# A change to a kernel

A Trainium2 kernel in raw Bass. Each change is traced through the code before it is run; then its result is given, and at the end why.

## The inputs

From the reference program:

~~~python
D_MODEL = 1024
BATCH = 1
SEQ = 256
DEPTH = 1
CHUNK = 64
Q_BLOCK = 128
DA_HEADS = 8
DA_HEAD_DIM = 64
SB_HEADS = 16
SB_HEAD_DIM = 64
DA_QK = DA_HEADS * DA_HEAD_DIM
DA_V = DA_HEADS * 2 * DA_HEAD_DIM
SB_W = SB_HEADS * SB_HEAD_DIM
IN_SIZES = (DA_QK, DA_QK, DA_QK, DA_QK, DA_V, SB_W, SB_W, SB_W, D_MODEL, D_MODEL)
IN_COLS = sum(IN_SIZES)
N_EXPERTS = 32
TOP_K = 4
D_EXPERT = D_MODEL
SWIGLU_LIMIT = 7.0
SWIGLU_ALPHA = 1.702
EXPERT_BLOCK = 256
EPS = 1e-6
kernel_name = "hybrid_diffattn_stickbreak_moe_adaln"
_drawn_inputs = setup_inputs
def setup_inputs(seed: int = 0) -> dict:
    key = jax.random.key(seed)
    ks = jax.random.split(key, 24)
    f32 = jnp.float32
    D, E, F = D_MODEL, N_EXPERTS, D_EXPERT
    nrm = lambda k, shape, s: jax.random.normal(k, shape, f32) * s
    return {
        "x": nrm(ks[0], (BATCH, SEQ, D), 1.0),
        "c": nrm(ks[1], (BATCH, D), 1.0),
        "w_ada": nrm(ks[2], (DEPTH, D, 6 * D), 0.5 * D ** -0.5),
        "b_ada": nrm(ks[3], (DEPTH, 6 * D), 0.02),
        "norm1_g": 1.0 + nrm(ks[4], (DEPTH, D), 0.02),
        "w_in": nrm(ks[5], (DEPTH, D, IN_COLS), D ** -0.5),
        "lam_q1": nrm(ks[6], (DEPTH, DA_HEAD_DIM), 0.1),
        "lam_k1": nrm(ks[7], (DEPTH, DA_HEAD_DIM), 0.1),
        "lam_q2": nrm(ks[8], (DEPTH, DA_HEAD_DIM), 0.1),
        "lam_k2": nrm(ks[9], (DEPTH, DA_HEAD_DIM), 0.1),
        "subln_g": 1.0 + nrm(ks[10], (DEPTH, 2 * DA_HEAD_DIM), 0.02),
        "w_pa": nrm(ks[11], (DEPTH, DA_V, D), DA_V ** -0.5),
        "w_pb": nrm(ks[12], (DEPTH, SB_W, D), SB_W ** -0.5),
        "w_o": nrm(ks[13], (DEPTH, D, D), D ** -0.5),
        "norm2_g": 1.0 + nrm(ks[14], (DEPTH, D), 0.02),
        "router_w": nrm(ks[15], (DEPTH, D, E), D ** -0.5),
        "router_b": nrm(ks[16], (DEPTH, E), 0.01),
        "w_gu": nrm(ks[17], (DEPTH, E, D, 2 * F), D ** -0.5),
        "b_gu": nrm(ks[18], (DEPTH, E, 2 * F), 0.02),
        "w_down": nrm(ks[19], (DEPTH, E, F, D), F ** -0.5),
        "b_down": nrm(ks[20], (DEPTH, E, D), 0.02),
        "final_g": 1.0 + nrm(ks[21], (D,), 0.02),
    }
def setup_inputs(seed=0):
    import zlib
    import numpy as np
    out = dict(_drawn_inputs(seed))
    spreads = {}
    factors = {'norm1_g': 3.512,
     'lam_q1': 4.032,
     'lam_k2': 8.0,
     'subln_g': 10.862,
     'b_gu': 8.0,
     'b_down': 34.804,
     'final_g': 20.578,
     'norm2_g': 3.26,
     'router_b': 4.493}
    for name, (base, spread) in spreads.items():
        noise = np.random.default_rng([zlib.crc32(name.encode()), seed]).standard_normal(out[name].shape)
        drawn = base * np.exp(spread * noise) if base else spread * noise
        out[name] = __import__('jax').numpy.asarray(drawn.astype(out[name].dtype))
    for name, factor in factors.items():
        out[name] = (out[name] * factor).astype(out[name].dtype)
    return out
~~~

## The kernel

This version passes the check below. Parts that the changes do not touch are left out, as marked.

~~~python
import math
from contextlib import ExitStack
import concourse.bass as bass
import numpy as np
from concourse import mybir
F32 = mybir.dt.float32
I32 = mybir.dt.int32
ALU = mybir.AluOpType
ACT = mybir.ActivationFunctionType
AX = mybir.AxisListType
P = 128
D = 1024
T = 256
KT = D // P
TT = T // P
DH = 64
DAH, SBH = 8, 16
CHUNKMASK = 64
NE, TOPK = 32, 4
EPS = 1e-6
LAM_INIT = 0.8 - 0.6 * math.exp(-0.3 * 0)
FAR = 1e30
LIMIT, ALPHA = 7.0, 1.702
CW = 512
ADA = 12
# ... lines 26 to 32 stand in the diff
VALUES = (4, 5, 10, 11)
CAP = 64
FCAP = 32
FURTHER_BLOCKS = (T - CAP) // FCAP
PAIRS = NE // 2
# ... lines 38 to 42 left out
        self.engine, self.sem, self.base, self.steps = engine, sem, 0, 0
    def then(self, instruction):
        instruction.then_inc(self.sem, 1)
        self.steps += 1
        self.engine.wait_ge(self.sem, self.base + self.steps)
    def start_at(self, base):
        self.base, self.steps = base, 0
def build(nc, x, c, w_ada, b_ada, norm1_g, w_in, lam_q1, lam_k1, lam_q2, lam_k2, subln_g, w_pa, w_pb, w_o,
          norm2_g, router_w, router_b, w_gu, b_gu, w_down, b_down, final_g, out):
    ctx = ExitStack()
    with ctx:
        def sb(name, shape, dt=F32):
            return ctx.enter_context(nc.sbuf_tensor(name, shape, dt))
        def sem(name):
            return ctx.enter_context(nc.semaphore(name))
        gu_ring = sb("gu_ring", [P, 16, 2048])
        down_ring = sb("down_ring", [P, 4, 2048])
        qkT = down_ring[:, :, :].rearrange("p s n -> p (s n)").rearrange("p (i b t) -> p i b t", i=2, b=16)
        v_sb = gu_ring[:, 8:10, :].rearrange("p i (t n) -> p i t n", t=TT)
        hT = gu_ring[:, 10, :].rearrange("p (k t) -> p k t", k=KT)
        g1b = gu_ring[:, 10, 0:D]
        g1diag = gu_ring[:, 10, D:2 * D].rearrange("p (k n) -> p k n", k=KT)
        gateT = gu_ring[:, 12:14, :].rearrange("p i (k t) -> p i k t", k=KT)
        oaT = gu_ring[:, 14, :].rearrange("p (k t) -> p k t", k=KT)
        obT = gu_ring[:, 15, :].rearrange("p (k t) -> p k t", k=KT)
        da_w = gu_ring[:, 15, 0:768].rearrange("p (b n) -> p b n", b=2)
        da_wT = gu_ring[:, 15, 768:1536].rearrange("p (b n) -> p b n", b=2)
        mergedT = gu_ring[:, 11, :].rearrange("p (k t) -> p k t", k=KT)
# ... lines 71 to 76 stand in the diff
            at[0] += n
            assert at[0] <= 5120
            return scratch[:, at[0] - n:at[0]]
        da_s = part(4 * 384).rearrange("p (b m n) -> p b m n", b=2, m=2)
        sb_q = part(2 * 384).rearrange("p (b n) -> p b n", b=2)
        rows = (scratch[:, at[0]:at[0] + CW], scratch[:, at[0] - 768:at[0] - 768 + CW], scratch[:, 0:CW])
        ada_sum = scratch[:, at[0]:at[0] + ADA_COLS]
        second_sum = scratch[:, at[0] + 2 * CW:at[0] + 4 * CW]
# ... lines 85 to 107 left out
        before = sb("before", [P, P])
# ... lines 109 to 116 left out
        bgu = sb("bgu", [P, NE, 16])
# ... lines 118 to 143 left out
        bank = [ctx.enter_context(nc.psum_tensor(f"bank{n}", [P, 512], F32)) for n in range(8)]
# ... lines 145 to 155 left out
        filled = sem("filled")
# ... lines 157 to 169 left out
        vec_ready = sem("vec_ready")
        lam_done = sem("lam_done")
        lam_exp = sem("lam_exp")
        sq_done = sem("sq_done")
        ms_ready = sem("ms_ready")
        root_ready = sem("root_ready")
        xn_ready = sem("xn_ready")
# ... lines 177 to 182 stand in the diff
        exp_ready = sem("exp_ready")
        w_ready = sem("w_ready")
        wT_done = sem("wT_done")
        wT_ready = sem("wT_ready")
# ... lines 187 to 221 left out
        bgu_done = sem("bgu_done")
# ... lines 223 to 266 left out
        def group_chunk(group, h):
            return gu_ring[:, group_slots(group)[h], :].rearrange("p (k n) -> p k n", n=CW)
        def wait_group(eng, group, h):
            chunk = 2 * group + h
            eng.wait_ge(slot_in[group_slots(group)[h]], (chunk // 8 + 1) * 16)
# ... lines 272 to 295 left out
        EMPTIED_HT = KT
        block = ctx.enter_context(nc.Block())
        @block.sync
        def _(sp):
            def load_gu(expert, half, j):
                first = 8 * half + 2 * j
                sp.dma_start(gu_ring[:, first:first + 2, :].rearrange("p r n -> p (r n)"),
                             w_gu[0, bass.ds(expert, 1), j * 2 * P:(j + 1) * 2 * P, :]
                             .rearrange("a (p r) n -> p (a r n)", r=2)).then_inc(slot_in[first], 16)
# ... lines 305 to 314 left out
            for a in range(2):
                for kt in range(KT):
                    if (a, kt) == (0, 2):
                        for rows_, src in ((slice(R_C, R_N1), c[0, :].rearrange("(r f) -> r f", f=P)),
# ... lines 319 to 322 left out
                            sp.dma_start(xn[rows_, 0, 0:P], src).then_inc(small_in, 16)
                    sp.dma_start(ada_chunk(kt, a), w_ada[0, kt * P:(kt + 1) * P, 0:ADA_COLS]
                                 .rearrange("p (q n) -> p q n", q=2)[:, :, a * CW:(a + 1) * CW]).then_inc((ada_in, ada_late)[a][kt], 16)
                for n in range(2):
                    load_group_chunk(n, a)
            for n, (w, g) in enumerate(GROUPS):
                if n < 2:
                    continue
                if n == len(GROUPS) - 1:
                    sp.wait_ge(sbpv_done, SBH)
                    for half in range(2):
                        sp.dma_start(y_sb[64 * half:64 * half + NE, :], b_down[0, :, half * 512:(half + 1) * 512]
# ... lines 335 to 337 left out
                    load_gu(1, 1, 0)
                if n >= 4:
                    former = GROUPS[n - 4]
                    if former[0] == "ada":
# ... lines 342 to 347 stand in the diff
                                 router_w[0, :, :].rearrange("(j p r) e -> p j (r e)", p=P, r=2)).then_inc(router_in, 16)
                    sp.dma_start(rb_sb[:], router_b[0:1, :]).then_inc(router_in, 16)
                for h in range(2):
                    slot = group_slots(n)[h]
                    if w == "ada":
                        kt, cols = 2 * (g % 4) + h, slice(g // 4 * ADA_COLS, (g // 4 + 1) * ADA_COLS)
                        sp.dma_start(gu_ring[:, slot, :], w_ada[0, kt * P:(kt + 1) * P, cols]).then_inc(slot_in[slot], 16)
                    else:
                        load_group_chunk(n, h)
            for j in range(4):
                if j == 2:
                    sp.wait_ge(merged_ready, 4)
                    for pair in (2, 3):
                        load_gu(1, 1, pair)
                if j < 3:
                    sp.wait_ge(filled, 2 * (len(FILL) - 3 + j))
                else:
                    sp.wait_ge(mixed_done, 4)
                load_gu(0, 0, j)
            sp.wait_ge(x1_ready, 4)
            sp.wait_ge(g2b_done, 1)
# ... lines 369 to 372 left out
            def load_gu_pair(item, half, j):
                if j == 0:
                    passes_made = sp.value_load(passes[0:1, 2, bass.ds(item - 1, 1)], min_val=1, max_val=T * TOPK // FCAP + 1)
                sp.wait_ge(gu_used, item * 8 + (2 * j - 14))
                if j == 0:
                    sp.wait_ge(f_gu_done, passes_made)
                load_gu(item, half, j)
            def load_down_half(item, a):
                sp.wait_ge(down_used, item * 2 + (a - 1))
# ... lines 382 to 385 left out
            sp.wait_ge(passes_ready, 1)
# ... lines 387 to 408 left out
            sp.wait_ge(down_used, 2 * NE - 1)
            sp.dma_start(fgb, final_g.partition_broadcast(P)).then_inc(fg_in, 16)
            for tt in range(TT):
                sp.wait_ge(out_ready, tt + 1)
                sp.dma_start(out[0, tt * P:(tt + 1) * P, :], xres[:, tt, :]).then_inc(out_done, 16)
            sp.wait_ge(out_done, 16 * TT)
# ... lines 415 to 444 left out
        def _(act):
            own = Order(act, act_own)
            A = nc.scalar.activation
            for row, a, b in ((R_LQ, lam_q1, lam_q2), (R_LK, lam_k1, lam_k2)):
                act.dma_start(xn[row:row + 1, 0, 0:DH], a[0:1, :]).then_inc(small_in, 16)
                act.dma_start(xn[row:row + 1, 0, DH:P], b[0:1, :]).then_inc(small_in, 16)
# ... lines 451 to 456 left out
            for tt in range(TT):
                A(hT[:, 4 * tt:4 * tt + 4, :], xres[:, tt, :].rearrange("p (k t) -> p k t", k=4), ACT.Square,
                  accum_out=stat[:, tt:tt + 1]).then_inc(sq_done, 1)
            act.wait_ge(ms_ready, 1)
            A(stat[:, 4:6], stat[:, 2:4], ACT.Sqrt).then_inc(root_ready, 1)
            act.wait_ge(lam_done, 1)
            for n in range(2):
                A(lam[:, n:n + 1], bank[(7, 4)[n]][:, 256:257], ACT.Exp).then_inc(lam_exp, 1)
            def copy_rows(part_):
                act.wait_ge(ada_summed, part_)
                A(rows[part_], bank[5][:, :], ACT.Copy).then_inc(rows_ready, 1)
            act.wait_ge(ada_first, 1)
            A(rows[0][:, 0:T], bank[5][:, 0:T], ACT.Copy).then_inc(rows_ready, 1)
            act.wait_ge(xT_done, 4)
            for kt in range(KT):
                if kt % 4 == 0:
# ... lines 473 to 479 stand in the diff
                if g >= 12:
# ... lines 481 to 488 stand in the diff
                A(dst, src, function, scale=scale).then_inc(emptied, 1)
            def differential(s):
                if s < DAH:
                    m = s % 2
                    for i in range(2):
                        for t in range(TT):
                            act.wait_ge(max_ready, 4 * s + 2 * i + t + 1)
                            span = slice(0, 128) if t == 0 else slice(128, 384)
                            A(da_s[:, i, m, span], da_s[:, i, m, span], ACT.Exp,
                              bias=smax[:, i, 2 * m + t:2 * m + t + 1],
                              accum_out=ssum[:, i, 2 * m + t:2 * m + t + 1]).then_inc(exp_ready, 1)
                if s >= 3:
# ... lines 501 to 504 left out
                    A(da_wT[:, h % 2, :], bank[6][:, 0:384], ACT.Copy).then_inc(wT_ready, 1)
# ... lines 506 to 515 left out
            A(osq[:], osq[:], ACT.Sqrt).then_inc(root_ready, 1)
            nc.scalar.preload_act_table(ACT.Sigmoid)
            def keep_and_stop(h):
# ... lines 519 to 522 left out
                A(sb_q[:, h % 2, :], z, ACT.Sigmoid, scale=-1.0).then_inc(beta_ready, 1)
                if h >= 3:
                    act.wait_ge(sbaT_done, h - 2)
                A(sb_s[:, h % 3, :], z, ACT.Sigmoid).then_inc(sigma_ready, 1)
            def turned(h):
# ... lines 528 to 530 left out
                A(sb_a[:, h % 3, :], bank[2 + h % 4][:, 0:384], ACT.Copy).then_inc(sbaT_ready, 1)
            for s in range(24):
                if s % 2 == 1 and s < 16:
                    empty(12 + s // 4, (s // 2) % 2, turn_gate(s // 2))
                elif s % 2 == 1:
                    half, h = (s - 16) // 4, (s // 2) % 2
                    act.wait_ge(filled, 2 * FILL["pa", half] + h + 1)
                    b = 4 * half + 2 * h
                    A(mergedT[:, b:b + 2, :].rearrange("p k t -> p (k t)"), bank[turn_pa(s // 2 - 8) % 2][:, :], ACT.Copy
                      ).then_inc(emptied, 1)
                if s in (7, 9, 11, 13):
                    n = (s - 7) // 2
                    act.wait_ge(oaT_done, n + 1)
                    A(oaT[:, 2 * n:2 * n + 2, :].rearrange("p k t -> p (k t)"), bank[turn_oaT(n) % 2][:, :], ACT.Copy,
                      scale=nsub[:, 0:1]).then_inc(emptied, 1)
                if s == 19:
                    for n in range(2):
                        act.wait_ge(g1b_done, n + 1)
                        A(g1b[:, n * 512:(n + 1) * 512], bank[turn_g1b(n) % 2][:, :], ACT.Copy).then_inc(emptied, 1)
# ... lines 550 to 556 left out
            A(g2b, bank[TURN_G2B % 2][:, :], ACT.Copy).then_inc(emptied, 1)
            for tt in range(TT):
# ... lines 559 to 562 left out
                A(xn[:, tt, :], xres[:, tt, :], ACT.Square, accum_out=stat[:, tt:tt + 1]).then_inc(sq_done, 1)
                act.wait_ge(ms_ready, 3 + tt)
                A(stat[:, 4 + tt:5 + tt], stat[:, 2 + tt:3 + tt], ACT.Sqrt).then_inc(root_ready, 1)
            for tt in range(TT):
                act.wait_ge(top_ready, tt + 1)
                A(r_b[:, tt, :], lg[:, tt, :], ACT.Exp, bias=small[:, tt:tt + 1]).then_inc(gexp_ready, 1)
            def copy_back(item):
                act.wait_ge(back_done, item + 2)
                A(back[:], bank[5][:, 0:T], ACT.Copy).then_inc(back_ready, 1)
# ... lines 572 to 580 left out
            def expert(item):
                count = further_count(act, item)
                act.wait_ge(g_done, item + 1)
                A(in_blocks(g_raw), by_fours(bank[0][:, :]), ACT.Copy).then_inc(raw_ready, 1)
                act.wait_ge(gmin_ready, item + 1)
                A(sig, g_sb, ACT.Sigmoid, scale=ALPHA).then_inc(sig_ready, 1)
                act.wait_ge(gu_used, item * 8 + 8)
                A(in_blocks(u_raw), by_fours(bank[1][:, :]), ACT.Copy).then_inc(raw_ready, 1)
# ... lines 589 to 591 left out
            def further(b, k):
                act.wait_ge(f_taken, k + 1)
                A(in_blocks(f_x), bank[4][:, 0:2 * P].rearrange("s (p r) -> s r p", r=2), ACT.Copy).then_inc(f_xraw, 1)
                act.wait_ge(f_back_done, k + 1)
                A(f_back, bank[5][:, 0:T], ACT.Copy).then_inc(f_back_ready, 1)
                act.wait_ge(f_gu_done, k + 2)
                A(in_blocks(g_raw), by_fours(bank[0][:, :]), ACT.Copy).then_inc(f_raw, 1)
                act.wait_ge(f_gmin, k + 1)
                A(sig[:, :, :, 0:FCAP], g_sb[:, :, :, 0:FCAP], ACT.Sigmoid, scale=ALPHA).then_inc(f_sig, 1)
# ... lines 601 to 607 left out
            def final_root(tt):
                act.wait_ge(ms_ready, 5 + tt)
                A(stat[:, 4 + tt:5 + tt], stat[:, 2 + tt:3 + tt], ACT.Sqrt, scale=1.0 / D).then_inc(root_ready, 1)
# ... lines 611 to 619 left out
        def _(dve):
            own = Order(dve, dve_own)
            V = nc.vector
            def root_mean(n, tiles_done):
                dve.wait_ge(sq_done, 2 * tiles_done)
                V.tensor_scalar(stat[:, 2:4], stat[:, 0:2], 1.0 / D, EPS, ALU.mult, ALU.add).then_inc(ms_ready, 1)
# ... lines 626 to 628 left out
            V.tensor_copy(vec[:], bank[7][:, 0:R_END]).then_inc(vec_ready, 1)
            dve.wait_ge(vec_ready, 1)
            V.tensor_tensor(lam[:, 3:4], vec[:, R_LQ:R_LQ + 1], vec[:, R_LK:R_LK + 1], ALU.mult).then_inc(vec_ready, 1)
            V.tensor_scalar(nsub[:], vec[:, R_SUB:R_SUB + 1], 1.0 - LAM_INIT, None, ALU.mult).then_inc(vec_ready, 1)
# ... lines 633 to 637 left out
            V.tensor_copy(c_cols, vec[:, R_C:R_C + KT].unsqueeze(2).to_broadcast([P, KT, 32])).then_inc(vec_ready, 1)
# ... lines 639 to 645 left out
            own.then(V.tensor_tensor(lam[:, 2:3], lam[:, 1:2], lam[:, 0:1], ALU.subtract))
            own.then(V.tensor_scalar(lam[:, 2:3], lam[:, 2:3], -LAM_INIT, None, ALU.add))
# ... lines 648 to 651 left out
            def first_norm(a):
# ... lines 653 to 655 left out
                own.then(V.tensor_tensor(of(mod[:, 0:16]), of(bank[7][:, 0:16]), of(vec[:, R_ADA:R_ADA + 16]), ALU.add))
                V.scalar_tensor_tensor(a1[:, 4 * a:4 * a + 4], mod[:, M_SC1 + 4 * a:M_SC1 + 4 * a + 4], 1.0,
                                       vec[:, R_N1 + 4 * a:R_N1 + 4 * a + 4], op0=ALU.add, op1=ALU.mult).then_inc(mod_ready, 1)
            first_norm(0)
            summed = second_sum.rearrange("p (q n) -> p q n", q=2)
            for kt in range(KT):
                dve.wait_ge(ada_late[kt], 16)
                c_col = vec[:, R_C + kt:R_C + kt + 1]
                if kt == 0:
                    last = V.tensor_scalar(summed, ada_chunk(kt, 1), c_col, None, ALU.mult)
                else:
                    dve.wait_ge(ada_second, kt)
# ... lines 668 to 676 stand in the diff
                for h in range(2):
                    kt, group = 2 * (g % 4) + h, POS["ada", g]
                    wait_group(dve, group, h)
                    chunk, c_col = gu_ring[:, group_slots(group)[h], :], vec[:, R_C + kt:R_C + kt + 1]
                    if kt == 0:
                        last = V.tensor_scalar(ada_sum, chunk, c_col, None, ALU.mult)
                    else:
# ... lines 684 to 691 stand in the diff
                own.then(V.reciprocal(srec[:, b, :], ssum[:, b, :]))
                own.then(V.tensor_scalar(srec[:, b, 2:4], srec[:, b, 2:4], lam[:, 2:3], None, ALU.mult))
                for t in range(TT):
                    V.tensor_scalar(da_s[:, b, 0, SPAN[t]], da_s[:, b, 0, SPAN[t]], srec[:, b, t:t + 1], None,
# ... lines 696 to 700 left out
                for t in range(TT):
                    last = V.scalar_tensor_tensor(da_w[:, b, SPAN[t]], da_s[:, b, 1, SPAN[t]],
                                                  srec[:, b, 2 + t:3 + t], da_s[:, b, 0, SPAN[t]],
                                                  op0=ALU.mult, op1=ALU.add)
# ... lines 705 to 708 left out
            for s in range(DAH + 4):
# ... lines 710 to 713 left out
                if s < DAH:
                    m = s % 2
                    for i in range(2):
# ... lines 717 to 719 left out
                        V.scalar_tensor_tensor(da_s[:, i, m, :], dist[:], -(2.0 ** (-8.0 * (s - m + i + 1) / DAH)),
                                               bank[2 + i][:, 0:384], op0=ALU.mult, op1=ALU.add
# ... lines 722 to 726 left out
                if s >= 4:
                    h = s - 4
                    dve.wait_ge(pv_done, h + 1)
                    V.tensor_copy(oa[:, :, h * P:(h + 1) * P],
# ... lines 731 to 736 stand in the diff
            dve.wait_ge(xT_done, 4)
            own.then(V.tensor_tensor(sqv, oav, oav, ALU.mult))
            own.then(V.tensor_reduce(osq[:], sqv, AX.X, ALU.add))
            V.tensor_scalar(osq[:], osq[:], 1.0 / (2 * DH), EPS, ALU.mult, ALU.add).then_inc(ms_ready, 1)
# ... lines 741 to 751 left out
            for pair in range(SBH // 2 + 2):
# ... lines 753 to 757 left out
                if pair == 0:
                    dve.wait_ge(cols_done, ADA_PARTS + 1)
                    own.then(V.tensor_tensor(mod[:, 16:48], bank[7][:, 16:48], vec[:, R_ADA + 16:R_ADA + 48], ALU.add))
                    V.scalar_tensor_tensor(a2[:], mod[:, M_SC2:M_SC2 + 8], 1.0, vec[:, R_N2:R_N2 + 8],
                                           op0=ALU.add, op1=ALU.mult).then_inc(mod_ready, 1)
                if pair == SBH // 2:
                    dve.wait_ge(filled, 2 * FILL["in", 15] + 2)
# ... lines 765 to 767 left out
                if pair >= 2:
                    dve.wait_ge(sbpv_done, 2 * pair - 2)
                    V.tensor_copy(obT[:, pair - 2, :], bank[6 + pair % 2][:, 0:T]).then_inc(obT_ready, 1)
# ... lines 771 to 781 left out
            dve.wait_ge(emptied, EMPTIED_HT + turn_gate(7) + 1)
            for half in range(2):
                dve.wait_ge(emptied, EMPTIED_HT + turn_pa(2 * half + 1) + 1)
                own.then(V.tensor_tensor(mergedT[:, 4 * half:4 * half + 4, :], mergedT[:, 4 * half:4 * half + 4, :],
                                         gateT[:, 0, 4 * half:4 * half + 4, :], ALU.mult))
            for n in range(4):
                blk = slice(2 * n, 2 * n + 2)
                dst = mergedT[:, blk, :].rearrange("p k t -> p (k t)")
                dve.wait_ge(filled, 2 * FILL["pb", 0] + n + 1)
                own.then(V.tensor_tensor(tmp[:, n % 2, :], bank[2 + n][:, :],
                                         gateT[:, 1, blk, :].rearrange("p k t -> p (k t)"), ALU.mult))
                V.tensor_tensor(dst, dst, tmp[:, n % 2, :], ALU.add).then_inc(merged_ready, 1)
# ... lines 794 to 796 left out
            V.tensor_tensor(shift[:], shift[:], bank[1][:, KT * NE:(KT + 1) * NE], ALU.add).then_inc(shift_ready, 1)
            dve.wait_ge(shift_ready, 1)
            def route(tt):
# ... lines 800 to 812 left out
                V.tensor_tensor(sel[:, tt, :], sel[:, tt, :], r_a[:, tt, :], ALU.add).then_inc(sel_ready, 1)
                dve.wait_ge(sel_ready, tt + 1)
            def add_mixed(n):
                tt, cols = n // 2, slice((n % 2) * 512, (n % 2 + 1) * 512)
# ... lines 817 to 820 left out
                V.tensor_tensor(xres[:, tt, cols], xres[:, tt, cols], tmp[:, n % 2, :], ALU.add).then_inc(x1_ready, 1)
# ... lines 822 to 884 left out
            def add_given(item):
                for n in range(4):
                    tt, half = n // 2, n % 2
                    cols = slice(half * 512, (half + 1) * 512)
# ... lines 889 to 934 left out
            def further(expert, b, k):
# ... lines 936 to 963 left out
                for n in range(4):
                    tt, half = n // 2, n % 2
                    cols = slice(half * 512, (half + 1) * 512)
                    dve.wait_ge(f_given, k * 4 + (n + 1))
                    V.tensor_tensor(xres[:, tt, cols], xres[:, tt, cols], bank[n][:, :], ALU.add).then_inc(f_added, 1)
# ... lines 969 to 981 left out
            for tt in range(TT):
                dve.wait_ge(sq_done, 6 + 2 * tt)
                V.scalar_tensor_tensor(stat[:, 2 + tt:3 + tt], osq[:, 2 * tt:2 * tt + 1], D * EPS, osq[:, 2 * tt + 1:2 * tt + 2],
                                       op0=ALU.add, op1=ALU.add).then_inc(ms_ready, 1)
# ... lines 986 to 991 left out
        def _(pe):
            M = nc.tensor.matmul
# ... lines 994 to 1000 left out
            pe.wait_ge(vec_ready, 2)
# ... lines 1002 to 1005 left out
            def ada_products(kt, chunk):
                for q in range(4):
                    last = M(bank[5][32 * q:32 * q + 32, 0:T], c_cols[:, kt, :], chunk[:, q // 2, q % 2 * T:(q % 2 + 1) * T],
                             start=kt == 0, stop=kt == KT - 1, skip_group_check=True)
                return last
# ... lines 1011 to 1017 left out
            def ada_columns(part_):
                pe.wait_ge(rows_ready, part_ + 1)
                for q in (0, 2):
                    in_pairs = 4 * part_ + q in (M_SH2 // 4, M_SC2 // 4)
                    for blk in range(4):
                        cols = slice(16 * part_ + 4 * q + blk, 16 * part_ + 4 * q + blk + 5, 4)
                        first = 2 * P * (blk // 2) + blk % 2
# ... lines 1025 to 1027 left out
            pe.wait_ge(vec_ready, 4)
            for kt in range(4):
                pe.wait_ge(ada_in[kt], 16)
                ada_products(kt, ada_chunk(kt, 0))
            pe.wait_ge(xn_ready, 2)
            pe.wait_ge(lam_exp, 2)
            for kt in range(KT):
                for tt in range(TT):
                    last = nc.tensor.transpose(bank[kt // 2][:, (kt % 2) * T + tt * P:(kt % 2) * T + (tt + 1) * P],
                                               xn[:, tt, kt * P:(kt + 1) * P], ident[:])
                if kt % 2:
                    last.then_inc(xT_done, 1)
            for kt in range(4, KT):
                pe.wait_ge(ada_in[kt], 16)
                last = ada_products(kt, ada_chunk(kt, 0))
            last.then_inc(ada_first, 1)
            pe.wait_ge(rows_ready, 1)
            for blk in range(2):
                columns = bank[7][:, 0:16].rearrange("p (q h c n) -> p q h c n", q=2, h=2, n=2)[:, :, 0, :, blk]
                last = M(columns, rows[0][:, blk * P:(blk + 1) * P], first_of.rearrange("p (q c) -> p q c", q=2),
                         start=True, stop=True)
            last.then_inc(cols_done, 1)
            def take_turn(turn):
                pe.wait_ge(emptied, EMPTIED_HT + max(0, turn - 1))
                return bank[turn % 2]
            def project(g, h, b, turn):
                group = POS["in", g]
# ... lines 1055 to 1078 stand in the diff
                        for i in range(2):
                            part = slice(64 * i, 64 * i + 64)
                            q, k = qkT[part, 0, 4 * m + blk, :], qkT[part, 0, 8 + 4 * m + blk, :]
                            if n == 0:
                                M(bank[2 + i][:, 0:128], q[:, 0:P], k[:, 0:P], start=True, stop=True)
                            else:
                                M(bank[2 + i][:, 128:384], q[:, P:T], k, start=True, stop=True).then_inc(scores_done, 1)
# ... lines 1086 to 1093 left out
                if s >= 4:
# ... lines 1095 to 1098 left out
                    dst, wt = bank[4], da_wT[:, h % 2, :]
                    cols = slice(h * P, (h + 1) * P)
                    M(dst[:, 0:128], wt[:, 0:P], v_sb[:, 0, 0, cols], start=True, stop=True)
                    M(dst[:, 128:256], wt[:, P:2 * P], v_sb[:, 0, 0, cols], start=True, stop=False)
                    M(dst[:, 128:256], wt[:, 2 * P:3 * P], v_sb[:, 0, 1, cols], start=False, stop=True).then_inc(pv_done, 1)
            def project_rows(g, a):
                wait_group(pe, POS["in", g], a)
                for h in range(2):
                    dst = bank[((0, 1), (4, 6))[g][h]]
                    for b in range(2):
                        for kt in range(4 * a, 4 * a + 4):
                            if g == 0 and h == 0 and b == 0:
                                pe.wait_ge(emptied, max(2, kt + 1))
                            last = M(dst[:, b * T:(b + 1) * T],
                                     group_chunk(POS["in", g], a)[:, kt % 4, (2 * h + b) * P:(2 * h + b + 1) * P],
                                     hT[:, kt, :], start=kt == 0 and b == 0, stop=kt == KT - 1 and b == 1,
                                     skip_group_check=True)
                    if a == 1:
                        last.then_inc(filled, 1)
# ... lines 1118 to 1120 left out
            for blk in range(8):
                last = M(bank[7][:, 4 + blk + 4 * (blk // 4):5 + blk + 4 * (blk // 4)], second_sum[:, blk * P:(blk + 1) * P],
                         ones[:, 0:1], start=True, stop=True)
            last.then_inc(cols_done, 1)
            for g in range(2):
# ... lines 1126 to 1133 stand in the diff
                    if (g, h) == (7, 0):
                        ada_rows(1)
                    if (g, h) == (7, 1):
                        ada_columns(1)
                if g == 3:
                    pe.wait_ge(bgu_in, 16)
                    for n in range(4):
                        last = nc.tensor.transpose(bank[6][:, n * P:(n + 1) * P], bgu_rows[:, n:4 * P:4], ident[:])
                    last.then_inc(bgu_done, 1)
# ... lines 1143 to 1148 stand in the diff
                if pair >= 2:
                    pe.wait_ge(sbaT_ready, 2 * pair - 2)
                for n in range(2):
                    for i in range(2):
# ... lines 1153 to 1155 left out
                        if n == 0:
                            M(z[:, 0:128], q[:, 0:P], k[:, 0:P], start=True, stop=True)
                        else:
                            M(z[:, 128:384], q[:, P:T], k, start=True, stop=True).then_inc(z_done, 1)
# ... lines 1160 to 1165 left out
            def heads_values(pair):
# ... lines 1167 to 1173 left out
                for n in range(2):
                    for i in range(2):
                        h = 2 * pair + i
                        dst = bank[6 + pair % 2][64 * i:64 * i + 64, :]
                        a, cols = sb_a[:, h % 3, :], slice(h * DH, (h + 1) * DH)
                        if n == 0:
                            M(dst[:, 0:256], v_sb[:, 1, 0, cols], a[:, 0:256], start=True, stop=False,
                              skip_group_check=True)
                        else:
                            M(dst[:, 128:256], v_sb[:, 1, 1, cols], a[:, 256:384], start=False, stop=True,
                              skip_group_check=True).then_inc(sbpv_done, 1)
# ... lines 1185 to 1193 left out
            def branch_block(group, h, b, src, dst):
# ... lines 1195 to 1197 left out
                if b:
                    last.then_inc(filled, 1)
            for s in range(24):
                half, b = s // 2, s % 2
                if s in (8, 10, 12, 14):
                    n = (s - 8) // 2
                    pe.wait_ge(oa_ready, 1)
                    dst = take_turn(turn_oaT(n))
# ... lines 1206 to 1216 left out
                else:
                    group, turn = POS["pa", (half - 8) // 2], turn_pa(half - 8)
                    if b == 0:
                        take_turn(turn)
                        for h in range(2):
                            wait_group(pe, group, h)
# ... lines 1223 to 1230 left out
            for half in range(2):
                group = POS["pb", half]
                for h in range(2):
                    wait_group(pe, group, h)
                for n in range(4):
                    branch_block(group, n // 2, n % 2, obT, bank[2 + 2 * half + n // 2])
                if half == 0:
                    pe.wait_ge(diag_ready, 2 * KT)
                    dst = take_turn(TURN_G2B)
# ... lines 1240 to 1244 left out
                    dst = take_turn(TURN_G2B + 1)
                    M(dst[:, 0:KT * NE], ones[:], shifted.rearrange("p k e -> p (k e)"), start=True, stop=True)
                    M(dst[:, KT * NE:(KT + 1) * NE], ones[0:1, :], rb_sb[:], start=True, stop=True).then_inc(shift_done, 1)
            def mix(tt, half, kts):
                dst = bank[(0, 1, 6, 7)[2 * tt + half]]
                for kt in kts:
                    last = M(dst[:, :], mergedT[:, kt, tt * P:(tt + 1) * P],
                             group_chunk(POS["o", half], kt // 4)[:, kt % 4, :], start=kt == 0, stop=kt == KT - 1,
                             skip_group_check=True)
                return last
            def transpose_x1(tt, half, b):
                pe.wait_ge(x1_ready, 2 * tt + half + 1)
                for n in range(4):
                    first = half * 512 + (n // 2) * 2 * P + n % 2
# ... lines 1259 to 1323 left out
            def give(item):
                pe.wait_ge(y_ready, item + 2)
                pe.wait_ge(back_ready, item + 2)
                for n in range(4):
                    tt, a = n // 2, n % 2
                    rows_ = slice(64 * a, 64 * a + 64)
# ... lines 1330 to 1378 left out
            def further(expert, half, fills, k):
                pe.wait_ge(xraw_ready, expert + 2)
                pe.wait_ge(f_onehot, (expert + k) * 2 + 2)
                for tt in range(TT):
                    for q in range(4):
                        last = M(bank[4][FCAP * q:FCAP * (q + 1), 0:2 * P], f_pick[:, tt, :],
                                 xn[:, tt, q * 2 * P:(q + 1) * 2 * P], start=tt == 0, stop=tt == TT - 1,
                                 skip_group_check=True)
# ... lines 1387 to 1420 left out
                for n in range(4):
                    tt, a = n // 2, n % 2
                    rows_ = slice(64 * a, 64 * a + 64)
# ... lines 1424 to 1457 left out
~~~

## The check

Each version is built for the chip and then run in the instruction-level simulator with its race detector on. The run must end, and the outputs must be finite and agree with the reference within bounds. A version can fail by a data race, a semaphore race, a deadlock, NaN or inf, wrong values, a read of memory that it has not written, or a refusal by the build. The simulator fills memory that was never written with NaN and refuses most reads of bytes that still belong to an earlier tile.

## Change 1, to the kernel above

~~~diff
--- before.py
+++ after.py
@@ -26,7 +26,9 @@
 ADA_COLS = 2048
 ADA_PARTS = 3
 GROUPS = ([("in", g) for g in range(3)]
-          + [group for g in range(3, 11) for group in (("in", g), ("ada", g + 1))] + [("in", g) for g in range(11, 16)]
+          + [("in", 3), ("ada", 4), ("in", 4), ("in", 5), ("ada", 5), ("ada", 6)]
+          + [group for g in range(6, 10) for group in (("in", g), ("ada", g + 1))]
+          + [("in", 10), ("in", 11), ("ada", 11)] + [("in", g) for g in range(12, 16)]
           + [(w, half) for w in ("pa", "pb", "o") for half in range(2)])
 POS = {group: n for n, group in enumerate(GROUPS)}
 FILL = {group: n for n, group in enumerate(group for group in GROUPS if group[0] != "ada")}
@@ -71,6 +73,8 @@
         oa = gu_ring[:, 11, :].rearrange("p (t n) -> p t n", t=TT)
         xres = sb("xres", [P, TT, D])
         xn = sb("xn", [P, TT, D])
+        h_sums = xn[:, :, :].rearrange("p a (i k t) -> p (a i) k t", i=2, k=4)
+        w_sums = gu_ring[:, 12:15, :].rearrange("p i (k n) -> p i k n", k=4)
         scratch = sb("scratch", [P, 5120])
         at = [0]
         def part(n):
@@ -177,6 +181,10 @@
         xT_done = sem("xT_done")
         mod_ready = sem("mod_ready")
         emptied = sem("emptied")
+        h_sums_ready = sem("h_sums_ready")
+        w_sums_ready = sem("w_sums_ready")
+        value_products = sem("value_products")
+        values_added = sem("values_added")
         scores_done = sem("scores_done")
         scores_ready = sem("scores_ready")
         max_ready = sem("max_ready")
@@ -342,6 +350,8 @@
                         sp.wait_ge(ada_read, 2 * (former[1] - 4) + 2)
                     else:
                         sp.wait_ge(filled, 2 * FILL[former] + 2)
+                        if former[0] == "in" and former[1] in VALUES:
+                            sp.wait_ge(w_sums_ready, 4 * (former[1] // 6) + 4)
                 if n == 4:
                     sp.dma_start(bgu_rows, b_gu[0, :, :].rearrange("e (x f) -> (e x) f", f=4 * P)).then_inc(bgu_in, 16)
                     sp.dma_start(rw_sb[:].rearrange("p (j r) e -> p j (r e)", r=2),
@@ -473,7 +483,16 @@
                     act.wait_ge(mod_ready, kt // 4 + 1)
                 A(hT[:, kt, :], bank[kt // 2][:, (kt % 2) * T:(kt % 2 + 1) * T], ACT.Identity,
                   scale=a1[:, kt:kt + 1], bias=mod[:, M_SH1 + kt:M_SH1 + kt + 1]).then_inc(emptied, 1)
+            def value_copy(branch, n):
+                act.wait_ge(value_products, 6 * branch + (1, 3, 5, 5)[n])
+                tt, half = (0, 1, 0, 1)[n], (0, 1, 1, 0)[n]
+                A(v_sb[:, branch, tt, half * CW:(half + 1) * CW], bank[2 if n == 1 else 0][:, :], ACT.Copy
+                  ).then_inc(emptied, 1)
             def empty(g, h, turn):
+                if g in VALUES:
+                    for n in ((0,), (1,), (2, 3), ())[2 * (g % 2) + h]:
+                        value_copy(g // 6, n)
+                    return
                 act.wait_ge(filled, 2 * FILL["in", g] + h + 1)
                 branch, n = g // 6, g % 6
                 src, scale, function = bank[(4, 6)[h] if g == 1 else turn % 2][:, :], 1.0, ACT.Copy
@@ -481,8 +500,6 @@
                     b = 4 * (g % 2) + 2 * h
                     dst = gateT[:, (g - 12) // 2, b:b + 2, :].rearrange("p k t -> p (k t)")
                     function = ACT.Sigmoid
-                elif g in VALUES:
-                    dst = v_sb[:, branch, h, (n - 4) * CW:(n - 3) * CW]
                 else:
                     dst = qkT[:, branch, 4 * n + 2 * h:4 * n + 2 * h + 2, :].rearrange("p b t -> p (b t)")
                     scale = DH ** -0.5 if n < 2 else 1.0
@@ -668,9 +685,44 @@
                     last = V.scalar_tensor_tensor(summed, ada_chunk(kt, 1), c_col, summed, op0=ALU.mult, op1=ALU.add)
                 last.then_inc(ada_second, 1)
             first_norm(1)
-            dve.wait_ge(bgu_done, 1)
-            V.tensor_copy(bgu[:].rearrange("p e (x j) -> p j e x", j=4),
-                          bank[6][:, :].rearrange("p (j e x) -> p j e x", j=4, x=4)).then_inc(vec_ready, 1)
+            def h_quarter(tt, half):
+                return hT[:, 4 * half:4 * half + 4, tt * P:(tt + 1) * P]
+            dve.wait_ge(emptied, EMPTIED_HT)
+            own.then(V.tensor_tensor(h_sums[:, 0, :, :], h_quarter(1, 0), h_quarter(1, 1), ALU.add))
+            own.then(V.tensor_tensor(h_sums[:, 1, :, :], h_sums[:, 0, :, :], h_quarter(0, 0), ALU.subtract))
+            V.tensor_tensor(h_sums[:, 2, :, :], h_quarter(0, 0), h_quarter(1, 0), ALU.subtract).then_inc(h_sums_ready, 1)
+            V.tensor_tensor(h_sums[:, 3, :, :], h_quarter(0, 1), h_sums[:, 1, :, :], ALU.subtract).then_inc(h_sums_ready, 1)
+            def sum_weights(branch, n):
+                left, right = POS["in", 6 * branch + 4], POS["in", 6 * branch + 5]
+                if n == 0:
+                    if branch:
+                        dve.wait_ge(filled, 2 * FILL["in", 5] + 2)
+                    wait_group(dve, left, 0)
+                    wait_group(dve, right, 0)
+                    last = V.tensor_tensor(w_sums[:, 0, :, :], group_chunk(right, 0), group_chunk(left, 0), ALU.subtract)
+                elif n == 1:
+                    wait_group(dve, right, 1)
+                    dve.wait_ge(w_sums_ready, 4 * branch + 1)
+                    last = V.tensor_tensor(group_chunk(right, 0), group_chunk(right, 1), group_chunk(right, 0), ALU.subtract)
+                elif n == 2:
+                    last = V.tensor_tensor(w_sums[:, 1, :, :], group_chunk(right, 1), w_sums[:, 0, :, :], ALU.subtract)
+                else:
+                    wait_group(dve, left, 1)
+                    dve.wait_ge(w_sums_ready, 4 * branch + 3)
+                    last = V.tensor_tensor(w_sums[:, 2, :, :], group_chunk(left, 1), w_sums[:, 1, :, :], ALU.subtract)
+                last.then_inc(w_sums_ready, 1)
+            def add_values(branch, n):
+                tt, half = ((0, 0), (1, 1), (1, 1), (0, 1), (1, 0))[n]
+                if n < 4:
+                    dve.wait_ge(value_products, 6 * branch + (2, 4, 5, 6)[n])
+                if n == 4:
+                    dve.wait_ge(filled, 2 * FILL["in", 6 * branch + 5] + 2)
+                dve.wait_ge(emptied, EMPTIED_HT + 12 * branch + 8 + (1, 2, 3, 3, 4)[n])
+                if n == 2:
+                    dve.wait_ge(values_added, 5 * branch + 2)
+                dst = v_sb[:, branch, tt, half * CW:(half + 1) * CW]
+                other = v_sb[:, branch, 0, CW:2 * CW] if n == 2 else bank[(1, 3, None, 2, 3)[n]][:, :]
+                V.tensor_tensor(dst, dst, other, ALU.add).then_inc(values_added, 1)
             def ada_products(g):
                 if g == 8:
                     dve.wait_ge(ada_summed, 1)
@@ -684,8 +736,18 @@
                         dve.wait_ge(ada_read, 2 * (g - 4) + h)
                         last = V.scalar_tensor_tensor(ada_sum, chunk, c_col, ada_sum, op0=ALU.mult, op1=ALU.add)
                     last.then_inc(ada_read, 1)
-            for g in range(4, 7):
-                ada_products(g)
+            ada_products(4)
+            for n in range(4):
+                sum_weights(0, n)
+            dve.wait_ge(bgu_done, 1)
+            V.tensor_copy(bgu[:].rearrange("p e (x j) -> p j e x", j=4),
+                          bank[6][:, :].rearrange("p (j e x) -> p j e x", j=4, x=4)).then_inc(vec_ready, 1)
+            ada_products(5)
+            for n in range(2):
+                add_values(0, n)
+            ada_products(6)
+            for n in range(2, 5):
+                add_values(0, n)
             SPAN = [slice(0, 128), slice(128, 384)]
             def combine(h):
                 b = h % 2
@@ -731,6 +793,11 @@
                                   bank[4][:, 0:256].rearrange("p (t n) -> p t n", t=TT)).then_inc(pv_read, 1)
                 if s % 2 == 1 and s < DAH + 2:
                     ada_products(7 + s // 2)
+                if s in (7, 8):
+                    for n in (0, 1) if s == 7 else (2, 3):
+                        sum_weights(1, n)
+                for n in {9: (0, 1), 10: (2, 3), 11: (4,)}.get(s, ()):
+                    add_values(1, n)
             dve.wait_ge(pv_read, DAH)
             oav = oa.rearrange("p t (h n) -> p (t h) n", n=P)
             sqv = xn[:, :, :].rearrange("p t (h n) -> p (t h) n", n=P)
@@ -1055,24 +1122,59 @@
                 dst = bank[turn % 2]
                 if b == 0:
                     take_turn(turn)
+                    if h == 0 and g - 1 in VALUES:
+                        pe.wait_ge(emptied, EMPTIED_HT + 2 * g)
+                        pe.wait_ge(values_added, 5 * (g // 6) - 4)
                     for n in range(2):
                         wait_group(pe, group, n)
-                if g in VALUES:
-                    for kt in range(KT) if b == 0 else ():
-                        last = M(dst[:, :], hT[:, kt, h * P:(h + 1) * P], group_chunk(group, kt // 4)[:, kt % 4, :],
-                                 start=kt == 0, stop=kt == KT - 1)
-                        if kt == KT - 1:
-                            last.then_inc(filled, 1)
-                    return
                 cols = slice((2 * h + b) * P, (2 * h + b + 1) * P)
                 for kt in range(KT):
                     last = M(dst[:, b * T:(b + 1) * T], group_chunk(group, kt // 4)[:, kt % 4, cols],
                              hT[:, kt, :], start=kt == 0, stop=kt == KT - 1)
                 if b:
                     last.then_inc(filled, 1)
+            def values(branch, product):
+                left, right = POS["in", 6 * branch + 4], POS["in", 6 * branch + 5]
+                hs, ws = (lambda n: h_sums[:, n, :, :]), (lambda n: w_sums[:, n, :, :])
+                rows_, cols, into, first, last = (
+                    (hT[:, 0:4, 0:P], group_chunk(left, 0), 0, True, False),
+                    (hT[:, 4:8, 0:P], group_chunk(left, 1), 1, True, True),
+                    (hs(0), ws(0), 2, True, False),
+                    (hs(2), group_chunk(right, 0), 3, True, False),
+                    (hs(1), ws(1), 0, False, True),
+                    (hs(3), group_chunk(right, 1), 2, False, True),
+                    (hT[:, 4:8, P:T], ws(2), 3, False, True))[product]
+                if product < 2:
+                    take_turn(12 * branch + 8 + product)
+                    wait_group(pe, left, product)
+                if product == 2:
+                    pe.wait_ge(filled, 2 * FILL["in", 6 * branch + 4])
+                    pe.wait_ge(h_sums_ready, 2)
+                    pe.wait_ge(w_sums_ready, 4 * branch + 1)
+                if product == 3:
+                    pe.wait_ge(w_sums_ready, 4 * branch + 2)
+                if product == 4:
+                    pe.wait_ge(w_sums_ready, 4 * branch + 3)
+                    pe.wait_ge(emptied, EMPTIED_HT + 12 * branch + 9)
+                if product == 5:
+                    pe.wait_ge(emptied, EMPTIED_HT + 12 * branch + 10)
+                if product == 6:
+                    pe.wait_ge(w_sums_ready, 4 * branch + 4)
+                    pe.wait_ge(values_added, 5 * branch + 2)
+                for k in range(4):
+                    done = M(bank[into][:, :], rows_[:, k, :], cols[:, k, :], start=first and k == 0, stop=last and k == 3,
+                             skip_group_check=True)
+                    if k == 0 and product == 2:
+                        done.then_inc(filled, 2)
+                if product < 6:
+                    done.then_inc(value_products, 1)
+                else:
+                    done.then_inc(filled, 2)
             def differential(s):
                 if s < DAH:
                     blk, m = s // 2, s % 2
+                    if s == 0:
+                        pe.wait_ge(values_added, 5)
                     if s >= 1:
                         pe.wait_ge(scores_ready, 2 * s)
                     for n in range(2):
@@ -1126,8 +1228,12 @@
                 project_rows(g, 1)
             for g in range(2, 12):
                 for h in range(2):
-                    for b in range(2):
-                        project(g, h, b, 2 * g + h)
+                    if g in VALUES:
+                        for product in ((0, 1), (2, 3), (4, 5), (6,))[2 * (g % 2) + h]:
+                            values(g // 6, product)
+                    else:
+                        for b in range(2):
+                            project(g, h, b, 2 * g + h)
                     s = 2 * (g - 6) + h
                     if 0 <= s < DAH + 4:
                         differential(s)
@@ -1143,6 +1249,7 @@
             def heads_z(pair):
                 if pair == 0:
                     pe.wait_ge(scores_ready, 2 * DAH)
+                    pe.wait_ge(values_added, 10)
                 if pair == 1:
                     pe.wait_ge(pv_read, DAH)
                     pe.wait_ge(rows_ready, ADA_PARTS)
~~~

### Trace

1. The diff, hunk by hunk.
 - `GROUPS`: order is now in0-3, ada4, in4, in5, ada5, ada6, in6, ada7, in7, ada8, in8, ada9, in9, ada10, in10, in11, ada11, in12-15, then pa, pb and o.
 - New views: `h_sums` over `xn`, `w_sums` over `gu_ring` slots 12-14. New semaphores: `h_sums_ready`, `w_sums_ready`, `value_products`, `values_added`.
 - SP: value-weight slots also wait on `w_sums_ready`.
 - ACT: `value_copy` moves banks 0 and 2 to `v_sb`, with four `emptied` increments per branch.
 - DVE: `h_sums`, `sum_weights`, `add_values`; the `bgu` copy moves later; new calls at s=7 to 11.
 - PE: `values` makes seven half-depth products in banks 0-3; new waits in `project`, `differential` and `heads_z`.

2. Algebra. Let A be h by (tt, half), and B11, B21 the left chunks, B12, B22 the right ones. `h_sums`: S1=A21+A22, S2=S1-A11, S3=A11-A21, S4=A12-S2. `w_sums`: T1=B12-B11, right chunk 0 becomes T3=B22-B12, T2=B22-T1, and slot 2 holds B21-T2. Bank 0 gets A11·B11 and later S2·T2, giving U. Bank 1 gets A12·B21. Bank 2 gets S1·T1, then S4·B22. Bank 3 gets S3·T3, then A22·(B21-T2). The outputs are C11 = A11B11 + bank 1; C12 = U + bank 2; C21 = U + bank 3; C22 = S1T1 + S3T3 + U. `value_copy` and `add_values` form these sums. This is the Winograd scheme with right signs; the order of fp32 sums changes only rounding.

3. Shapes. `xn` is 2 x 1024, viewed as 4 x 4 x 128. `w_sums` is 3 x 4 x 512. Each matmul takes 128x128 and 128x512 operands and fills one 2 KiB bank. DVE reads at most one PSUM operand in each add. These are legal.

4. Accumulation flags. Product 0 starts bank 0 and product 4 continues with start False; bank 2 goes 2 then 5, bank 3 goes 3 then 6. Does another start clear the bits in between? Branch 0 has nothing else in banks 0-3 meanwhile. In branch 1, `differential(8..10)` only reaches its s>=4 work in bank 4 and the transposes read from bank 6, the score matmuls being under `s < DAH`. Mid-group reads are synchronised, which the Trainium skill's PSUM page says hardware allows.

5. Bank hazards, branch 0. `EMPTIED_HT + 8` covers g=0..3. Product 0 waits for HT+7, product 1 for HT+8. Copy 0 waits `value_products` 1, and product 4 waits HT+9 before touching bank 0. Copy 1 waits 3 and reads bank 2; product 5 waits HT+10. Add 1 waits 4 and reads bank 3; product 6 waits `values_added` 2. Copies 2 and 3 wait 5. Add 0 waits 2 for bank 1, add 3 waits 6 for bank 2, add 4 waits `filled` 12 for bank 3. g=6 waits HT+12 and `values_added` 1, which frees banks 0 and 1. `differential(0)` waits 5, which frees banks 2 and 3.

6. Branch 1. Here 12+8=20 matches ten groups of two. Are the scores of s=7 read before product 2 overwrites bank 2? Product 2 waits `w_sums_ready` 5, issued by DVE at s=7 after both score reads on its FIFO queue. Closed. `heads_z` waits 10 and g=12 waits HT+24 and 6.

7. `filled` counts. In4 used to add 2; now product 2's first matmul adds 2, taking 8 to 10, after products 0 and 1, since matmuls complete in order. Product 6 takes 10 to 12. Totals are unchanged. Is an increment of 2 legal on a matmul? The Trainium skill's overview says compute semaphores go by 1. No printed passing line uses 2, so this remains a small build risk; nothing printed refuses it, and the semaphore is counted in plain integers.

8. Ring reuse. Positions: in4=5, in5=6, in6=9, ada7=10. Loading group 9 waits `filled` 10 and `w_sums_ready` 4: PE has read left chunks 0 and 1, DVE has read both. Loading group 10 waits 12 and 4, so products 3 and 5 and the in-place T3 are finished. For branch 1, n=21 waits 22 and 8, n=22 waits 24 and 8. PE has no `wait_group` on the right chunks, but DVE waited on both before `w_sums_ready` 2, which product 3 requires.

9. DVE dependences. `h_sums` 0 and 1 use `own.then`, and 3 reads 1 after that wait. `sum_weights(n=1)` waits for n=0, which also serves n=2's read of T1; n=3 waits +3. Add 2 waits `values_added` 2 for its (1,1) block, and HT+11 for U. Add 3 then overwrites (0,1), which add 2 reads, with no wait on add 2. Is this a race? It is write after read on one engine. The Vector page says a held-back next op starts after the pipe empties, and its staleness warning concerns read after write. The older read has streamed its inputs ahead of the later write of the same addresses in a FIFO. It closes on order, with some doubt about the detector.

10. Aliases. `h_sums` overwrites `xn` after `emptied` HT, which follows `xT_done`, so PE transposes have finished. `sqv` reuses `xn` after add 4 of branch 1, which waits for product 6. `w_sums` branch 1 waits `filled` 12, past branch 0's last read. `gateT` and `oaT` are written by ACT after g>=12 fills, later than product 6 on PE. The storage of `bgu_rows` and `ada_chunk` is left out; for the latter, DVE's writes follow its own `summed` loop and `cols_done`, after PE's products.

11. Deadlock, start. `sum_weights(0)` needs groups 5 and 6: `filled` 4 and 6, with no dependence on later DVE work. ada5 needs 8, ada6 needs `ada_read` 2. Adds 0 and 1 need products up to 3 and copies 0 and 1. Product 6 needs those adds. ada7 needs `filled` 12, and DVE reads it only at s=1. No cycle.

12. Deadlock, s=7 to 11. s=7 needs in10 (`filled` 18) and in11 (`ada_read` 12, s=5 on DVE). PE products 2 and 3 need s=7; product 4 needs s=8, which needs `pv_done` 5 from `differential(8)`, earlier on PE. Product 6 needs s=9, which needs products up to 3, copy 1 and `differential(9)`. s=9's ada11 is group 19 and needs in9 filled. s=10 needs product 5 and copy 2; s=11 needs product 6. All point backwards.

13. Readers of `v_sb`: PE at s>=4 follows `values_added` 5 by order, and the stick-breaking values follow 10. `bgu` is now copied later, but PE's next bank 6 write waits on combined weights, behind it on DVE.

14. Weighing. No certain fault is found. The riskiest new access is the continuation of bank 3 by product 6 while DVE may read it, closed by `pe.wait_ge(values_added, 5 * branch + 2)`. Remaining doubts, in order: the unsynchronised write after read in step 9, the increment of 2, and the unseen place of `bgu_rows`. The forecast is a pass.

Verdict before the run: it passes the check (chance of passing: 80 in 100).

### Result

The version passed the check. It also gave the right result on a Trainium2 chip.

## Why change 1 passed

A near version failed with a data race:

~~~text
PsumBankConflict: PSUM bank conflict (core 0): DVE READ(bank0) and the earlier Activation READ(bank0) both use PSUM bank 0, partitions 0-31, and nothing orders them: the earlier instruction is Activation instruction #33 and engine DVE is only synchronized with Activation instructions through #31.
Prior Instruction I-725 : ACT Activation wait:S[value_products]>=5 out=[dt.float32@gu_ring_set+17408:[[32768, 128], [1, 512]]] in=[dt.float32@bank0_set:[[512, 128], [1, 512]], 0, 1, 0] func=ActivationFunctionType.Copy  update:S[emptied]++1
[cut]
~~~

From that version to this one:

~~~diff
--- before.py
+++ after.py
@@ -716,11 +716,12 @@
                 if n < 4:
                     dve.wait_ge(value_products, 6 * branch + (2, 4, 5, 6)[n])
-                else:
+                if n == 4:
                     dve.wait_ge(filled, 2 * FILL["in", 6 * branch + 5] + 2)
-                dve.wait_ge(emptied, EMPTIED_HT + 12 * branch + 8 + (1, 2, 2, 3, 4)[n])
+                dve.wait_ge(emptied, EMPTIED_HT + 12 * branch + 8 + (1, 2, 3, 3, 4)[n])
                 if n == 2:
                     dve.wait_ge(values_added, 5 * branch + 2)
                 dst = v_sb[:, branch, tt, half * CW:(half + 1) * CW]
-                V.tensor_tensor(dst, dst, bank[(1, 3, 0, 2, 3)[n]][:, :], ALU.add).then_inc(values_added, 1)
+                other = v_sb[:, branch, 0, CW:2 * CW] if n == 2 else bank[(1, 3, None, 2, 3)[n]][:, :]
+                V.tensor_tensor(dst, dst, other, ALU.add).then_inc(values_added, 1)
             def ada_products(g):
                 if g == 8:
@@ -1124,5 +1125,5 @@
                     if h == 0 and g - 1 in VALUES:
                         pe.wait_ge(emptied, EMPTIED_HT + 2 * g)
-                        pe.wait_ge(values_added, 5 * (g // 6) - 2)
+                        pe.wait_ge(values_added, 5 * (g // 6) - 4)
                     for n in range(2):
                         wait_group(pe, group, n)
~~~

The weak place is the shared use of bank 0 by ScalarE and VectorE. After product 4 that bank holds U, and `value_copy` n=2 and n=3 both read it behind `value_products` 5.

The near version's add n=2 also read bank 0 and waited only for `EMPTIED_HT` + 10. The message fits this: DVE is synchronized through Activation #31, the copy n=1. The named #33 writes offset 17408, which is slot 8 (16384) plus 1024, so it is copy n=3 into block (1, 0). Waiting for + 11 alone would cover copy n=2 but still leave n=3 unordered.

Here `other = v_sb[:, branch, 0, CW:2 * CW] if n == 2` takes U from the SBUF block that copy n=2 wrote, and the wait of + 11 is exactly that copy. VectorE no longer reads bank 0 in these adds, so copy n=3 cannot collide with it.

The other adds are apart too. Banks 1 and 3 have no ScalarE copy here, and add n=3 reads bank 2 after `emptied` + 11, past copy n=1.

The deciding rule comes from the message and the Trainium skill's PSUM page: two engines may not access one bank and quadrant at once, reads against reads included.

The trace in hindsight. The forecast was right. Step 5, with the HT+11 wait in step 9, carries most of the verdict: it gives the right counts for copies and adds. Step 9 notes that add 2 reads block (0,1), but neither step asks whether ScalarE and VectorE read one bank together, nor says that this read of `v_sb` is what keeps add 2 off bank 0; step 14 ranks bank 3 and product 6 as the riskiest. The result settles the increment of 2 on a matmul, and the detector reported nothing on add 3, which itself reads and overwrites in place the block that add 2 reads; that does not show the two to be ordered; the chip run gave right values too. Step 10 on `ada_chunk` and `cols_done`, and step 13 on the next bank 6 write, rested on left-out lines.

To carry over. When a change splits the emptying of a PSUM bank between ScalarE and VectorE, list every reader per bank and order even read against read; a wait that covers the copied value may not cover a later copy from the same bank.
